# A change to a kernel

A Trainium2 kernel in raw Bass. Each change is traced through the code before it is run; then its result is given, and at the end why.

## The inputs

From the reference program:

~~~python
D_MODEL = 2048
BATCH = 1
SEQ = 512
DEPTH = 1
DEC_BATCH = 1
DEC_SEQ = 32
PAST_LEN = 512
CHUNK = 64
RMS_EPS = 1e-6
GDN_HEADS = 8
GDN_HEAD_DIM = 128
GDN_WIDTH = GDN_HEADS * GDN_HEAD_DIM
GDN_CONV = 4
GDN_CONV_DIM = 3 * GDN_WIDTH
DIFF_HEADS = 8
DIFF_HEAD_DIM = 64
DIFF_V_DIM = 2 * DIFF_HEAD_DIM
DIFF_QK_WIDTH = DIFF_HEADS * 2 * DIFF_HEAD_DIM
DIFF_WIDTH = DIFF_HEADS * DIFF_V_DIM
ATTN_BLOCK = 128
MEM_TOKENS = 256
MEM_HEADS = 4
MEM_HEAD_DIM = D_MODEL // MEM_HEADS
PEER_HEADS = 8
PEER_N_KEYS = 128
PEER_EXPERTS = PEER_N_KEYS * PEER_N_KEYS
PEER_TOPK = 16
PEER_QUERY_DIM = 256
PEER_HALF = PEER_QUERY_DIM // 2
PEER_BLOCK = 128
IN_SIZES = (GDN_CONV_DIM, GDN_WIDTH, GDN_HEADS, GDN_HEADS, DIFF_QK_WIDTH, DIFF_QK_WIDTH, DIFF_WIDTH, D_MODEL, D_MODEL)
IN_COLS = sum(IN_SIZES)
kernel_name = 'hybrid_stream_gdn_diffattn_peer_step'
~~~

The reference program's inputs, by name, type and shape:

~~~text
x_prompt: float32 [1, 512, 2048]
x_sample: float32 [1, 32, 2048]
cache_diff_k: float32 [1, 1, 512, 8, 128]
cache_diff_v: float32 [1, 1, 512, 8, 128]
state_gdn: float32 [1, 1, 8, 128, 128]
state_conv: float32 [1, 1, 3, 3072]
cache_mem_k: float32 [1, 1, 256, 4, 512]
cache_mem_v: float32 [1, 1, 256, 4, 512]
mem_prompt: float32 [1, 256, 2048]
norm_mix_g: float32 [1, 2048]
w_in: float32 [1, 2048, 11280]
gdn_conv_w: float32 [1, 4, 3072]
gdn_a_log: float32 [1, 8]
gdn_dt_bias: float32 [1, 8]
gdn_norm_g: float32 [1, 128]
diff_lambda_q1: float32 [1, 64]
diff_lambda_k1: float32 [1, 64]
diff_lambda_q2: float32 [1, 64]
diff_lambda_k2: float32 [1, 64]
diff_subln_g: float32 [1, 128]
w_branch_a: float32 [1, 1024, 2048]
w_branch_b: float32 [1, 1024, 2048]
w_out: float32 [1, 2048, 2048]
norm_cross_g: float32 [1, 2048]
norm_mem_g: float32 [1, 2048]
w_mq: float32 [1, 2048, 2048]
w_mk: float32 [1, 2048, 2048]
w_mv: float32 [1, 2048, 2048]
w_mo: float32 [1, 2048, 2048]
norm_ffn_g: float32 [1, 2048]
peer_w_q: float32 [1, 2048, 2048]
peer_sub_keys: float32 [1, 8, 2, 128, 128]
peer_u: float32 [1, 16384, 2048]
peer_v: float32 [1, 16384, 2048]
final_norm_g: float32 [2048]
~~~

## The kernel

This version passes the check below. Parts that the changes do not touch are left out, as marked.

~~~python
from contextlib import ExitStack
import numpy as np
import concourse.bass as bass
from concourse import mybir
F32 = mybir.dt.float32
F32R = mybir.dt.float32r
U32 = mybir.dt.uint32
ACT = mybir.ActivationFunctionType
ALU = mybir.AluOpType
AX = mybir.AxisListType
P = 128
D = 2048
KD = D // P
NP_, NS = 512, 32
NT = NP_ + NS
HN = NT // 2
MEM = 256
HEADS = 8
DH = 128
CH = 64
NCH = NP_ // CH
NPAD = NP_ + CH
LEVELS = 6
MH, MD = 4, 512
EPS = 1e-6
NKEY = 128
TOPK = 16
QT = 5
R = 4
TAIL = 128
ND = NT - TAIL
Q_AT = (0, 128, 256, ND, 384)
Q_TAIL = 3
GT = 32
NGT = ND // GT
QUAD = 4
LAM_INIT = 0.2
T_MV, T_MK, T_GDN, T_FILL = 0, 16, 32, 64
T_MERGE, T_OUT, T_MQ, T_MO, T_PQ = 120, 136, 152, 168, 184
N_STREAM = T_PQ
N_FILL, F_GATE = T_MERGE - T_FILL, 24
F_TILE, F_HALF, F_SLOTS = 2 * KD, KD, 4
GDN_FILL = {"c_qb": 8, "c_kv": 16, "d_gu": 4, "d_a": 26, "d_r": (8, 7, 7, 7, 7), "a_x": 4, "d_rr": 9,
            "a_vn": 5, "a_o": 4}
ATT_FILL = {"vt": 4, "a": (8, 11, 13, 16, 15), "aT": 2, "obs": 3}
GDN_UNITS, ATT_UNITS = 128, 80
# ... lines 47 to 50 left out
N_WEIGHTS = T_PQ + 16
E_ROWS, E_V, E_END = 32, 16 + 128, 16 + 128 + 128
N_BLOCKS = NKEY // 8
ROW_B, ROW_C = 16, 24
ROW_D = ROW_C + 4 * NGT
CONST = {}
# ... lines 57 to 61 left out
N_CONST = _n
SMALL = {}
# ... lines 64 to 69 left out
N_SMALL = _n
def program(nc, t):
    with ExitStack() as ctx:
        def sem(name):
            return ctx.enter_context(nc.semaphore(name))
        base = -(-nc.sbuf_base // 32) * 32
        ring = ctx.enter_context(nc.sbuf_tensor("ring", [P, R, D], F32))
        H = ctx.enter_context(nc.sbuf_tensor("H", [P, KD, NT], F32))
        BIG = 2 * KD * NT
        OAB_N = HEADS * NPAD + HEADS * NT
        arena = ctx.enter_context(nc.sbuf_tensor("arena", [P, BIG + OAB_N], F32))
        TMP_N = 7680
        tmp = ctx.enter_context(nc.sbuf_tensor("tmp", [P, TMP_N], F32))
        const = ctx.enter_context(nc.sbuf_tensor("const", [P, N_CONST], F32))
        small = ctx.enter_context(nc.sbuf_tensor("small", [P, N_SMALL], F32))
        lamb = ctx.enter_context(nc.sbuf_tensor("lamb", [P, 8], F32))
        psum = ctx.enter_context(nc.psum_tensor("psum", [P, 8, 512], F32))
        def view(buf, start, *shape):
            n = int(np.prod(shape))
            v = buf[:, start:start + n]
            if len(shape) == 2:
                v = v.rearrange("p (a b) -> p a b", a=shape[0])
            if len(shape) == 3:
                v = v.rearrange("p (a b c) -> p a b c", a=shape[0], b=shape[1])
            return v, start + n
        def cst(name, rows=P):
            o, w = CONST[name]
            return const[0:rows, o:o + w]
        def sml(name):
            o, w = SMALL[name]
            return small[:, o:o + w]
# ... lines 101 to 105 left out
        X, _ = view(arena, 0, KD, NT)
        M, _ = view(arena, KD * NT, KD, NT)
        QKV, qkv_end = view(arena, 0, 3 * HEADS, NPAD)
        OA, _ = view(arena, BIG, HEADS, NPAD)
        OB, _ = view(arena, BIG + HEADS * NPAD, HEADS, NT)
        OC, _ = view(arena, BIG, KD, NT)
# ... lines 112 to 126 left out
        NORMS = ["mem", "mix", "cross", "ffn", "final"]
        def norm_halves(name):
            return [(0, MEM)] if name == "mem" else [(0, HN), (HN, HN)]
        def norm_act(act, name, src, dst):
            m = NORMS.index(name)
            for c in range(4):
                nc.scalar.activation(dst[:, 4 * c:4 * c + 4, :], src[:, 4 * c:4 * c + 4, :],
                                     ACT.Square).then_inc(sq_ready, 1)
            act.wait_ge(ss_ready, m + 1)
            halves = norm_halves(name)
            nc.scalar.activation(root[:, 0:len(halves), 0:halves[0][1]],
                                 psum[:, 4:4 + len(halves), 0:halves[0][1]],
                                 ACT.Sqrt, bias=eps, scale=1.0 / D).then_inc(root_ready, 1)
        def norm_pe(pe, name, dst):
            m = NORMS.index(name)
            for c in range(4):
                pe.wait_ge(sq_ready, 4 * m + c + 1)
                for k in range(4 * c, 4 * c + 4):
                    for b, (o, w) in enumerate(norm_halves(name)):
                        mm = nc.tensor.matmul(psum[:, 4 + b, 0:w], ones, dst[:, k, o:o + w],
                                              start=(k == 0), stop=(k == KD - 1))
            mm.then_inc(ss_ready, 1)
        def norm_dve(dve, name, src, dst, gain, quarter=None):
            m = NORMS.index(name)
            dve.wait_ge(root_ready, m + 1)
# ... lines 152 to 164 left out
        def freed(tile):
            return tile - (N_FILL if tile >= T_MERGE else 0) - 2 - T_MK + 1
# ... lines 167 to 179 left out
        def done(off, i=None, per=None):
            off -= N_FILL if off >= T_MERGE else 0
            return off + 1 if i is None else i * per + (off + 1)
# ... lines 183 to 190 left out
        BG = arena[0:64, a_end:a_end + NPAD]
# ... lines 192 to 228 left out
        def hc(ap, w=CH):
            return ap.rearrange("p (h c) -> p h c", c=w)
        def bW(rows):
            return psum[0:rows, 6:8, :].rearrange("p b (h c) -> p (b h) c", c=DH)
# ... lines 233 to 272 left out
        def hregion(start, a, b):
            return view(H[:, :, :].rearrange("p a b -> p (a b)"), start, a, b)
# ... lines 275 to 289 left out
        AT_RING, AT_H, AT_X = 0, R * D, R * D + KD * NT
        AT_M = AT_X + KD * NT
        AT_OAB = AT_M + KD * NT
        AT_TMP = AT_OAB + OAB_N
        def placed(name, offset, shape, dt=F32R):
            v = nc.alloc_sbuf_tensor_at(name, [P] + list(shape), dt, offset=base + 4 * offset)
            return v[tuple(slice(None) for _ in range(1 + len(shape)))]
        def as_f32(ap):
            return ap.bitcast(F32)
        e_raw = [ring[:, b, :] for b in range(R)]
        e_lo = [placed(f"e_lo{b}", AT_RING + b * D, [D]) for b in range(R)]
        e_hi = [placed(f"e_hi{b}", AT_X + b * D, [D]) for b in range(2)]
# ... lines 302 to 316 left out
        last, e = view(arena, e, 1, NKEY)
        last = last[:, 0, :]
# ... lines 319 to 329 left out
        tiu = ctx.enter_context(nc.sbuf_tensor("tiu", [P, QT, 2 * TOPK], U32))
        selu = ctx.enter_context(nc.sbuf_tensor("selu", [P, 3, QT, TOPK], U32))
        eidx = ctx.enter_context(nc.sbuf_tensor("eidx", [P, P], U32))
        pk = {n: sem("peer_" + n) for n in
              "keys_in qs s sev top gexp sl slT slTe eq g gev gfree hTp hTe idx".split()}
        x_saved, x_back = sem("x_saved"), sem("x_back")
        hid, e = view(tmp, 0, 2, ND)
        slotT, e = view(tmp, e, 3, 4 * P)
        OH = []
# ... lines 339 to 344 left out
        CQ = QUAD * ND
        c_hi = [placed(f"c_hi{b}", AT_TMP + 2 * ND + 2 * b * CQ, [QUAD, ND]) for b in range(2)]
        c_lo = [placed(f"c_lo{b}", AT_TMP + 2 * ND + (2 * b + 1) * CQ, [QUAD, ND]) for b in range(2)]
        assert 2 * ND + 4 * CQ <= TMP_N
        hidv = [view(arena, BIG + 2 * b * CQ, QUAD, ND)[0] for b in range(2)]
        gatv = [view(arena, BIG + (2 * b + 1) * CQ, NGT, QUAD * GT)[0] for b in range(2)]
        assert 4 * CQ <= OAB_N
        pick_v = [view(arena, KD * NT + b * D, 1, D)[0][:, 0, :] for b in range(4)]
        Y = H[:, :, :]
        Z = M
        e_in = [sem(f"e_in{b}") for b in range(R)]
        e_rounded, e_split, e_end = sem("e_rounded"), sem("e_split"), sem("e_end")
        h_made, h_rounded, h_split = sem("h_made"), sem("h_rounded"), sem("h_split")
        q_free, hid_free, hid_ready = sem("q_free"), sem("hid_free"), sem("hid_ready")
# ... lines 359 to 361 left out
        hidv_in, gatv_in = [sem(f"hidv_in{b}") for b in range(2)], [sem(f"gatv_in{b}") for b in range(2)]
        c_ready, c_rounded, c_split = sem("c_ready"), sem("c_rounded"), sem("c_split")
        y_full, y_free, y_out = sem("y_full"), sem("y_free"), sem("y_out")
        def upto(count, reg=None, per=0):
            return count if reg is None else reg * per + count
        def tail_slots(r):
            if r < ROW_C:
                return range(0)
            if r < ROW_D:
                return range((r - ROW_C) * 3 // 2, (r - ROW_C + 1) * 3 // 2)
            done = 6 * NGT
            return range(min(TAIL, done + (r - ROW_D) * 6 // 5), min(TAIL, done + (r - ROW_D + 1) * 6 // 5))
        def tail_two(r):
            return [*tail_slots(r), *tail_slots(r + 1)]
        ROW_DOTS = max(r for r in range(NKEY) if len(tail_slots(r)))
        block = ctx.enter_context(nc.Block())
        @block.sync
        def _(sp):
# ... lines 380 to 386 left out
            def next_tile(i, k):
                return t["weights"][bass.ds(i * R + k, 1)].rearrange("o p n -> p (o n)")
            with sp.Fori(1, T_FILL // R + 1) as i:
                for k in range(R):
                    sp.wait_ge(tile_done, i * R + (k - R + 1))
                    sp.dma_start(ring[:, k, :], next_tile(i, k)).then_inc(w_full[k], 16)
            for tile in range(T_FILL + R, T_MERGE + R):
                sp.wait_ge(fill_full, 2 * (tile - R - T_FILL + 1))
                sp.dma_start(ring[:, tile % R, :], t["weights"][tile]).then_inc(w_full[tile % R], 16)
            with sp.Fori(T_MERGE // R + 1, N_STREAM // R) as i:
                for k in range(R):
                    sp.wait_ge(tile_done, i * R + (k - R + 1 - N_FILL))
                    sp.dma_start(ring[:, k, :], next_tile(i, k)).then_inc(w_full[k], 16)
            def load(n, src, reg=None, per=0):
                if reg is None and n < R:
                    sp.wait_ge(tile_done, N_STREAM - N_FILL - R + n + 1)
                else:
                    sp.wait_ge(e_end, upto(n - R + 1, reg, per))
                sp.dma_start(e_raw[n % R], src).then_inc(e_in[n % R], 16)
            def queries_and_rows(reg=None):
                for j in range(2):
                    query = t["weights"][T_PQ + j] if reg is None else \
                        t["weights"][bass.ds(reg * 2 + (T_PQ + j), 1)].rearrange("o p n -> p (o n)")
                    row = t["uT"][j] if reg is None else \
                        t["uT"][bass.ds(reg * 2 + j, 1)].rearrange("o p n -> p (o n)")
                    load(2 * j, query, reg, 4)
                    load(2 * j + 1, row, reg, 4)
            queries_and_rows()
            with sp.Fori(1, ROW_B // 2) as i:
                queries_and_rows(i)
            for r in range(ROW_B, NKEY - 8):
                load(r + 16, t["uT"][r])
            for b in range(2):
                sp.wait_ge(g_out[b], 16 * ((NGT + 1 - b) // 2))
            def load_quad(k):
                b = k % 2
                sp.wait_ge(hid_out[1], 16 * (QUAD // 2) * (k + 1))
                sp.wait_ge(hid_out[0], 16 * (QUAD // 2) * (k + 1))
                if k >= 2:
                    sp.wait_ge(c_split, k - 1)
                sp.dma_start(hidv[b], t["hid"][QUAD * k:QUAD * k + QUAD].rearrange("r p n -> p r n"))\
                    .then_inc(hidv_in[b], 16)
                sp.dma_start(gatv[b], t["gates"][:, :, QUAD * k:QUAD * k + QUAD, :].rearrange("t p r n -> p t (r n)"))\
                    .then_inc(gatv_in[b], 16)
            for k in range(2):
                load_quad(k)
            for r in range(NKEY - 8, NKEY):
                load(r + 16, t["uT"][r])
            for B in range(N_BLOCKS):
                for half in range(2):
                    for p in range(4):
                        m = 4 * B + p
                        cols = slice(half * D // 2, (half + 1) * D // 2)
                        n = E_V + 8 * B + 4 * half + p
                        sp.wait_ge(e_end, n - R + 1)
                        sp.dma_start(e_raw[n % R].rearrange("p (r n) -> p r n", r=2),
                                     t["v"][2 * m:2 * m + 2, :, cols].rearrange("r p n -> p r n"))\
                            .then_inc(e_in[n % R], 16)
                    if B < N_BLOCKS - 1:
                        load_quad(2 * B + 2 + half)
            sp.wait_ge(norm_ready, len(NORMS))
            sp.dma_start(t["y"], Z).then_inc(y_out, 16)
            sp.wait_ge(y_out, 16)
        @block.gpsimd
        def _(pool):
            nc.gpsimd.memset(xp[:, :, 0:3], 0.0).then_inc(zeroed, 1)
            for g in range(4):
                pool.wait_ge(staged, g + 1)
                pool.dma_start(t["mem_v"][:, :, g * 512:(g + 1) * 512], stage[g % 2]).then_inc(stage_out[g % 2], 16)
            for k in range(KD):
                pool.wait_ge(staged, 4 + k + 1)
                pool.dma_start(t["mem_k"][k], stage[k % 2][:, 0, 0:MEM]).then_inc(stage_out[k % 2], 16)
            pool.wait_ge(norm_ready, 2)
            nc.gpsimd.memset(QKV[:, :, NT:NPAD], 0.0)
            nc.gpsimd.memset(OA[:, :, NT:NPAD], 0.0)
            nc.gpsimd.memset(BG, 0.0)
            pool.drain().then_inc(zeroed, 1)
            pool.wait_ge(ba_done, 1)
            nc.gpsimd.memset(Sp, 0.0).then_inc(zeroed, 1)
            pool.wait_ge(conv_done, 3 * HEADS)
            pool.wait_ge(qk_done, HEADS)
            pool.dma_start(t["conv_state"], conv_out).then_inc(outs, 16)
            pool.wait_ge(s["d_s"], NCH)
            pool.dma_start(t["state_p"], Sp).then_inc(outs, 16)
            pool.wait_ge(outs, 32)
            pool.dma_start(Sp, t["state_in"]).then_inc(state_in, 16)
            pool.wait_ge(s["d_s"], NCH + 1)
            pool.dma_start(t["state_s"], Sp).then_inc(outs, 16)
            def rows_of(h):
                for j, src in enumerate((t["q_rows"], t["k_rows"], t["v_rows"])):
                    pool.dma_start(rows[h % 2][:, j, :], src[h]).then_inc(rows_in[h % 2], 16)
            def cache_of(h):
                pool.dma_start(kc, t["cache_k"][h]).then_inc(at["cache_in"], 16)
                pool.dma_start(vc, t["cache_v"][h]).then_inc(at["cache_in"], 16)
# ... lines 481 to 497 left out
            pool.dma_start(X, t["xT"]).then_inc(x_again, 16)
            with pool.Fori(0, KD // 2) as i:
                for b in range(2):
                    src = t["gate_in"][:, bass.ds(i * 2 + b, 1)].rearrange("g o p n -> p (g o) n")
                    pool.wait_ge(merged, i * 2 + (b + 1))
                    pool.dma_start(gate2[b], src).then_inc(gate_in[b], 16)
            for b in range(2):
                pool.wait_ge(stage_out[b], 16 * 10)
            with pool.Fori(0, MH) as h:
                srcs = [t["mem_k"][bass.ds(h * 4, 4)].rearrange("c p n -> p c n"),
                        t["cmem_k"][bass.ds(h * 4, 4)].rearrange("c p n -> p c n"),
                        t["mem_v"][:, :, bass.ds(h * MD, MD)],
                        t["cmem_v"][:, :, bass.ds(h * MD, MD)]]
                pool.wait_ge(ca["qfree"], h + 1)
                for dst, src in zip((mkp, mks, mvp, mvs), srcs):
                    pool.dma_start(dst, src).then_inc(ca_kv, 16)
            pool.wait_ge(x_done, 2)
            pool.dma_start(t["x_mid"], X).then_inc(x_saved, 16)
# ... lines 516 to 518 left out
            def save_hid(r, reg=None, per=0):
                dst = t["hid"][r] if reg is None else \
                    t["hid"][bass.ds(reg * per + r, 1)].rearrange("o p n -> p (o n)")
                pool.wait_ge(hid_ready, upto(r + 1, reg, per))
                pool.dma_start(dst, hid[:, r % 2, :]).then_inc(hid_out[r % 2], 16)
            with pool.Fori(0, ROW_C // 2) as i:
                for q in range(2):
                    save_hid(q, i, 2)
            pool.wait_ge(pk["idx"], 1)
            def take_u(k):
                if k >= 2:
                    pool.wait_ge(dotted, k - 1)
                pool.indirect_dma_start(pick_u[k % 2], None, t["u"], bass.IndirectOffsetOnAxis(eidx[:, k:k + 1], 0))\
                    .then_inc(u_picked[k % 2], 16)
            for r in range(ROW_C, NKEY):
                for k in tail_slots(r + 1) if r > ROW_C else tail_two(r):
                    take_u(k)
                save_hid(r)
                if r < ROW_D and r % 4 == 3:
                    g = (r - ROW_C) // 4
                    pool.wait_ge(pk["gev"], g + 1)
                    pool.dma_start(t["gates"][g], Gs[g % 2]).then_inc(g_out[g % 2], 16)
            pool.wait_ge(e_end, E_V)
            pool.dma_start(Y, t["x_mid"]).then_inc(x_back, 16)
            experts = t["v"].rearrange("r p n -> (r p) n")
            for k in range(TAIL):
# ... lines 545 to 549 left out
        def _(pe):
            pe.wait_ge(consts_in, 32)
            def wait_first(semaphore, value):
                pe.wait_ge(semaphore, value)
                pe.sem_inc(pe_turn, 1)
# ... lines 555 to 597 left out
            def fill(u, units):
                for u in range(u, u + units):
# ... lines 600 to 603 left out
                    if k == 0 and half >= 2:
                        pe.wait_ge(fill_free, half - 1)
                    b = half % 2
                    mm = nc.tensor.matmul(psum[:, b, 0:HN], ring[:, tile % R, k * P:(k + 1) * P],
# ... lines 608 to 611 left out
            def gdn_block(c, u):
# ... lines 613 to 680 left out
                pe.wait_ge(s["a_o"], one)
                nc.tensor.matmul(bG, ones, sqo, start=True, stop=True).then_inc(s["p_oss"], 1)
                return u
            pe.wait_ge(qk_done, HEADS)
# ... lines 685 to 807 left out
            pe.wait_ge(ca["oev"], 2 + 16)
            with pe.Fori(0, 4) as i:
                for k in range(4):
                    gemm_tile(pe, (i, 4, T_MO + k), OC)
            norm_pe(pe, "ffn", H)
            for k in range(KD):
                if k % 4 == 0:
                    pe.wait_ge(h_made, k // 4 + 1)
                mm = nc.tensor.transpose(psum[:, 4 + k // 4, (k % 4) * P:(k % 4 + 1) * P], H[:, k, ND:NT], ident)
                if k % 4 == 3:
                    mm.then_inc(pk["hTp"], 1)
            def split_products(n, c):
                w_hi, w_lo = e_hi[n % 2][:, c * P:(c + 1) * P], e_lo[n % R][:, c * P:(c + 1) * P]
                return (w_hi, h_hi), (w_hi, h_lo), (w_lo, h_hi)
            def query_tile(n, j, reg):
                pe.wait_ge(e_split, upto(n + 1, reg, 4))
                pe.wait_ge(q_free, upto(j + 1, reg, 2))
                for c in range(KD):
                    if reg is None and j == 0 and c % 4 == 0:
                        pe.wait_ge(h_split, c // 4 + 1)
                    for i, (w, h) in enumerate(split_products(n, c)):
                        for b in range(2):
                            mm = nc.tensor.matmul(psum[:, b, 0:HN], w, h[:, c, b * HN:(b + 1) * HN],
                                                  start=(c == 0 and i == 0), stop=(c == KD - 1 and i == 2))
                mm.then_inc(e_end, 1)
            def row_tile(n, r, reg=None, per=0, rows=0):
                pe.wait_ge(e_split, upto(n + 1, reg, per))
                pe.wait_ge(hid_free, upto(r + 1, reg, rows))
                for c in range(KD):
                    for i, (w, h) in enumerate(split_products(n, c)):
                        mm = nc.tensor.matmul(psum[:, 2 + r % 2, 0:ND], w, h[:, c, 0:ND],
                                              start=(c == 0 and i == 0), stop=(c == KD - 1 and i == 2))
                mm.then_inc(e_end, 1)
            def scores(j, reg):
                key = skT[:, j, :] if reg is None else skT[:, bass.ds(reg * 2 + j, 1), :].rearrange("p o n -> p (o n)")
                pe.wait_ge(pk["qs"], upto(j + 1, reg, 2))
                pe.wait_ge(pk["sev"], upto(j + 1, reg, 2))
                for q in range(QT):
                    rows = P if q < 4 else NS
                    out = psum[0:rows, 4 + 2 * j + q // 4, (q % 4) * P:(q % 4 + 1) * P]
                    mm = nc.tensor.matmul(out, qps[:, j, Q_AT[q]:Q_AT[q] + rows], key, start=True, stop=True)
                mm.then_inc(pk["s"], 1)
            def queries_and_rows(reg=None):
                for j in range(2):
                    query_tile(2 * j, j, reg)
                    row_tile(2 * j + 1, j, reg, 4, 2)
                    if reg is None and j == 0:
                        pe.wait_ge(pk["keys_in"], 16)
                        pe.wait_ge(pk["hTe"], 4)
                    scores(j, reg)
            queries_and_rows()
            with pe.Fori(1, ROW_B // 2) as i:
                queries_and_rows(i)
            for r in range(ROW_B, ROW_C):
                row_tile(r + 16, r)
                if r == ROW_C - 3:
                    pe.wait_ge(pk["sl"], 1)
                    for j in range(3):
                        for b, q in enumerate((0, 1, 2, 4)):
                            mm = nc.tensor.transpose(psum[:, 4 + j, b * P:(b + 1) * P], slots[:, j, q, :], ident)
                    mm.then_inc(pk["slT"], 1)
            def gate_step(step, reg=None):
                pe.wait_ge(pk["eq"], upto(step + 1, reg, 16))
                pe.wait_ge(pk["gfree"], upto(step + 1, reg, 16))
                for n in range(4):
                    mm = nc.tensor.matmul(psum[:, 4 + step % 4, n * P:(n + 1) * P], OH[step % 2][:, 1, n],
                                          OH[step % 2][:, 0, n], start=True, stop=True)
                mm.then_inc(pk["g"], 1)
            with pe.Fori(0, NGT // 2) as i:
                for q in range(8):
                    row_tile(ROW_C + q + 16, ROW_C + q, i, 8, 8)
                    for g in range(2):
                        gate_step(2 * q + g, i)
            for r in range(ROW_D - 4, ROW_D):
                row_tile(r + 16, r)
                for g in range(2):
                    gate_step(2 * (r - ROW_C) + g)
            with pe.Fori(0, (NKEY - ROW_D) // 4) as i:
                for q in range(4):
                    row_tile(ROW_D + q + 16, ROW_D + q, i, 4, 4)
            pe.wait_ge(pk["gfree"], 8 * NGT + 4)
            pe.wait_ge(hid_free, NKEY + 2)
            pe.sem_inc(y_free, 8)
            def pair_tile(half, p, reg):
                n = E_V + 4 * half + p
                quad = p // 2
                pe.wait_ge(e_split, upto(n + 1, reg, 8))
                if half == 0 and p % 2 == 0:
                    pe.wait_ge(c_split, upto(quad + 1, reg, 2))
                for d in range(8):
                    if p == 0:
                        pe.wait_ge(y_free, upto(8 * half + d + 1, reg, 16))
                    for r in range(2):
                        cols = slice((r * 8 + d) * P, (r * 8 + d + 1) * P)
                        w_hi, w_lo = e_hi[n % 2][:, cols], e_lo[n % R][:, cols]
                        for j, (w, c) in enumerate(((w_hi, c_hi), (w_hi, c_lo), (w_lo, c_hi))):
                            mm = nc.tensor.matmul(psum[:, d, 0:ND], w, c[quad][:, 2 * (p % 2) + r, :],
                                                  start=(p == 0 and r == 0 and j == 0),
                                                  stop=(p == 3 and r == 1 and j == 2))
                    if p == 3:
                        mm.then_inc(y_full, 1)
                if p == 3:
                    pe.drain().then_inc(e_end, 1)
                else:
                    mm.then_inc(e_end, 1)
            with pe.Fori(0, N_BLOCKS) as i:
                for half in range(2):
                    for p in range(4):
                        pair_tile(half, p, i)
            pe.wait_ge(tail_sum, TAIL)
            pe.wait_ge(y_free, 16 * N_BLOCKS + 4)
            for k in range(KD):
                mm = nc.tensor.transpose(psum[:, k // 4, (k % 4) * P:(k % 4 + 1) * P], ytok[:, k * P:(k + 1) * P],
                                         ident)
                if k % 4 == 3:
                    mm.then_inc(tail_T, 1)
            pe.wait_ge(y_free, 16 * N_BLOCKS + 8)
            norm_pe(pe, "final", Z)
        @block.scalar
        def _(act):
            act.wait_ge(consts_in, 32)
            act.wait_ge(mem_in, 16)
            norm_act(act, "mem", memT, hmT)
            for g in range(4):
                act.wait_ge(tile_done, T_MV + 4 * g + 4)
                if g >= 2:
                    act.wait_ge(stage_out[g % 2], 16)
                nc.scalar.activation(stage[g % 2], psum[:, 2 * (g % 2):2 * (g % 2) + 2, :], ACT.Copy)\
                    .then_inc(mv_free, 1)
                act.drain().then_inc(staged, 1)
            for n in range(KD):
                act.wait_ge(tile_done, T_MK + n + 1)
                act.wait_ge(stage_out[n % 2], 16 * (2 + n // 2))
                nc.scalar.activation(stage[n % 2][:, 0, 0:MEM], psum[:, 2 * (n % 2), 0:MEM], ACT.Copy)\
                    .then_inc(acc_free, 1)
                act.drain().then_inc(staged, 1)
            act.wait_ge(x_in, 16)
            norm_act(act, "mix", X, H)
            act.wait_ge(lam_parts, 1)
            nc.scalar.activation(lamb[:, 2:4], lamb[:, 0:2], ACT.Exp).then_inc(lam_exp, 1)
            act.wait_ge(ba_full, 1)
            act.wait_ge(zeroed, 2)
            ba = psum[:, 6:8, 0:HN]
            def halves(ap):
                return ap.rearrange("p (h n) -> p h n", n=HN)
            bgw = BG[:, 0:NT]
            dt, al = sml("dt_bias")[32:40, :], sml("a_log")[32:40, :]
            nc.scalar.activation(halves(bgw[0:8, :]), ba[0:8], ACT.Sigmoid)
            nc.scalar.activation(halves(bgt[32:40, 0:NT]), ba[32:40], ACT.Abs, bias=dt)
            nc.scalar.activation(halves(bgw[32:40, :]), ba[32:40], ACT.Relu, bias=dt).then_inc(ba_free, 1)
            act.drain()
            nc.scalar.activation(bgt[32:40, 0:NT], bgt[32:40, 0:NT], ACT.Exp, scale=-1.0)
            nc.scalar.activation(lamb[32:40, 6:7], al, ACT.Exp)
            act.drain()
            nc.scalar.activation(bgt[32:40, 0:NT], bgt[32:40, 0:NT], ACT.Ln, bias=1.0).then_inc(ba_parts, 1)
            state = sml("conv_state").rearrange("p (c n) -> p c n", n=3)
            act.wait_ge(zeroed, 1)
            with act.Fori(0, HEADS) as i:
                for j in range(3):
                    tail = state[:, bass.ds(i * 3 + j, 1), :].rearrange("p o n -> p (o n)")
# ... lines 968 to 976 left out
                    if j < 2:
# ... lines 978 to 980 left out
                        nc.scalar.activation(sqk[:, j, :], cq[:, j, :], ACT.Square).then_inc(qk_sq, 1)
                    else:
                        v = QKV[:, bass.ds(i + 2 * HEADS, 1), :].rearrange("p o n -> p (o n)")
                        nc.scalar.activation(v[:, 0:NP_], yc[:, j, 0:NP_], ACT.Silu)
# ... lines 985 to 992 left out
            def serve(u, units):
                for half in range(u // F_HALF, (u + units) // F_HALF):
                    n, b, slot = half // 2, half % 2, half % F_SLOTS
                    cols = slice(b * HN, (b + 1) * HN)
                    if n < F_GATE:
                        dst = t[("q_rows", "k_rows", "v_rows")[n % 3]][n // 3][:, cols]
                    else:
                        dst = t["gate_in"][(n - F_GATE) // KD, (n - F_GATE) % KD][:, cols]
                    act.wait_ge(fill_full, half + 1)
                    if half >= F_SLOTS:
                        act.wait_ge(fill_out[slot], 16 * (half // F_SLOTS))
                    nc.scalar.activation(fst[:, slot, :], psum[:, b, 0:HN], ACT.Copy,
                                         scale=0.125 if n < F_GATE and n % 3 == 0 else 1.0).then_inc(fill_free, 1)
                    act.wait_ge(fill_free, half + 1)
                    act.dma_start(dst, fst[:, slot, :]).then_inc(fill_out[slot], 16)
                return u + units
            def gdn_block(c, dyn, u):
# ... lines 1010 to 1089 left out
            with act.Fori(0, 4) as i:
                for k in range(4):
                    dst = M[:, bass.ds(i * 4 + k, 1), :].rearrange("p o (h n) -> p (o h) n", n=HN)
                    act.wait_ge(tile_done, done(T_MQ + k, i, 4))
                    nc.scalar.activation(dst, acc[k % 2], ACT.Copy, scale=MD ** -0.5).then_inc(acc_free, 1)
            act.drain()
            act.sem_inc(ca["oev"], 2)
# ... lines 1097 to 1123 left out
            def round_e(n, reg=None, per=0):
                act.wait_ge(e_in[n % R], upto(16 * (n // R + 1), reg, 16 * per // R))
                if reg is not None or n >= 2:
                    act.wait_ge(e_end, upto(n - 1, reg, per))
                nc.scalar.activation(e_hi[n % 2], e_raw[n % R], ACT.Copy).then_inc(e_rounded, 1)
            def query_out(n, j, reg=None):
                act.wait_ge(e_end, upto(n + 1, reg, 4))
                nc.scalar.activation(halves(qps[:, j, :]), psum[:, 0:2, 0:HN], ACT.Copy).then_inc(q_free, 1)
                act.drain().then_inc(pk["qs"], 1)
            def row_out(n, r, reg=None, per=0, rows=0):
                act.wait_ge(e_end, upto(n + 1, reg, per))
                if reg is not None or r >= 2:
                    act.wait_ge(hid_out[r % 2], upto(16 * (r // 2), reg, 8 * rows))
                nc.scalar.activation(hid[:, r % 2, :], psum[:, 2 + r % 2, 0:ND], ACT.Gelu_apprx_tanh)\
                    .then_inc(hid_free, 1)
                act.drain().then_inc(hid_ready, 1)
# ... lines 1140 to 1148 left out
            def queries_and_rows(reg=None):
                for j in range(2):
                    query_out(2 * j, j, reg)
                    round_e(2 * j + 2, reg, 4)
                    row_out(2 * j + 1, j, reg, 4, 2)
                    round_e(2 * j + 3, reg, 4)
# ... lines 1155 to 1169 left out
            def gate_out(step):
                g, k = step // 8, step % 8
                dst = Gs[g % 2][:, :, 4 * k:4 * k + 4].rearrange("p a n -> p n a")
                act.wait_ge(pk["g"], step + 1)
                if k == 0 and g >= 2:
                    act.wait_ge(g_out[g % 2], 16 * (g // 2))
                nc.scalar.activation(dst, psum[:, 4 + step % 4, :].rearrange("p (n a) -> p n a", n=4),
                                     ACT.Copy).then_inc(pk["gfree"], 1)
                if k == 7:
                    act.drain().then_inc(pk["gev"], 1)
            def round_c(k):
                act.wait_ge(c_ready, k + 1)
                if k >= 2:
                    act.wait_ge(e_end, E_V + 8 * (k // 2 - 1) + 4 + 2 * (k % 2) + 2)
                nc.scalar.activation(c_hi[k % 2], hidv[k % 2], ACT.Copy).then_inc(c_rounded, 1)
            for r in range(ROW_C, NKEY):
                row_out(r + 16, r)
# ... lines 1187 to 1207 left out
        def _(dve):
# ... lines 1209 to 1256 left out
            def over_heads(mask):
                return mask.unsqueeze(1).to_broadcast([CH, HEADS, CH])
# ... lines 1259 to 1368 left out
            with dve.Fori(0, 4) as i:
                for d in range(4):
# ... lines 1371 to 1379 left out
                    dve.drain().then_inc(merged, 1)
            def residual(first):
                with dve.Fori(0, 4) as i:
                    for k in range(4):
                        dst = X[:, bass.ds(i * 4 + k, 1), :].rearrange("p o (h n) -> p (o h) n", n=HN)
                        dve.wait_ge(tile_done, done(first + k, i, 4))
                        nc.vector.tensor_tensor(dst, dst, acc[k % 2], ALU.add).then_inc(acc_free, 1)
                dve.drain().then_inc(x_done, 1)
            dve.wait_ge(x_again, 16)
            residual(T_OUT)
            norm_dve(dve, "cross", X, H, sml("g_cross"))
            with dve.Fori(0, MH) as h:
                dve.wait_ge(ca["s"], h * 2 + 1)
                nc.vector.tensor_reduce(mst[:, 0:4], psum[:, 4:6, :].rearrange("p b (q n) -> p (b q) n", n=MEM),
                                        AX.X, ALU.max, negate=True).then_inc(ca["m"], 1)
                dve.wait_ge(ca["s"], h * 2 + 2)
                nc.vector.tensor_reduce(mst[0:NS, 4:5], psum[0:NS, 6, 0:MEM], AX.X, ALU.max, negate=True)\
# ... lines 1397 to 1409 left out
            NEG = -3.0e38
# ... lines 1411 to 1416 left out
            def split_e(n, reg=None, per=0):
                dve.wait_ge(e_rounded, upto(n + 1, reg, per))
                nc.vector.tensor_tensor(e_lo[n % R], e_raw[n % R], as_f32(e_hi[n % 2]), ALU.subtract)\
                    .then_inc(e_split, 1)
            split_e(0)
            nc.vector.memset(tv[:, 4, :], 0.0)
# ... lines 1423 to 1427 left out
            def tiles(buf, lo, hi):
                return [buf[0:P if q < 4 else NS, q, lo:hi] for q in range(QT)]
# ... lines 1430 to 1454 left out
            def candidates(i):
# ... lines 1456 to 1469 left out
                dve.drain()
            def best_of(cols):
                for q in range(QT):
                    nc.vector.max(bestv[:, q, 8:16], cwork[:, q, :])
# ... lines 1474 to 1483 left out
                dve.drain()
            def keys_of(a, cols):
                four = [P, QT, TOPK, TOPK]
                eq4 = eqb.rearrange("p (q k) j -> p q k j", q=QT)
                nc.vector.tensor_tensor(eq4, abf[:, a].unsqueeze(3).to_broadcast(four),
                                        iota[:, 0:TOPK].unsqueeze(1).unsqueeze(1).to_broadcast(four),
                                        ALU.is_equal)
                dve.drain()
                nc.vector.tensor_tensor(eq4, eq4, tif4[:, :, a, :].unsqueeze(2).to_broadcast(four), ALU.mult)
                dve.drain()
                nc.vector.tensor_reduce(slots[:, a, :, cols], eq4, AX.X, ALU.add)
                dve.drain()
            top_keys(0, 0)
            split_e(3)
            split_e(4)
            with dve.Fori(0, HEADS - 1) as i:
                cols = bass.ds(i * TOPK, TOPK)
                top_keys(i, 1)
                split_e(5, i, 4)
                candidates(i)
                split_e(6, i, 4)
                best_of(cols)
                top_keys(i, 2)
                split_e(7, i, 4)
                keys_of(0, cols)
                split_e(8, i, 4)
                keys_of(1, cols)
            cols = slice((HEADS - 1) * TOPK, HEADS * TOPK)
            top_keys(HEADS - 1, 1)
            split_e(33)
            candidates(HEADS - 1)
            split_e(34)
            best_of(cols)
            split_e(35)
            for a in range(2):
                keys_of(a, cols)
            dve.sem_inc(pk["top"], 1)
            split_e(36)
# ... lines 1522 to 1540 left out
            def one_hots(step):
                oh = OH[step % 2]
                if step >= 2:
                    dve.wait_ge(pk["g"], step - 1)
                for n in range(4):
                    tok = 4 * step + n
                    nc.vector.tensor_scalar(oh[:, 0, n], iota, slotT[:, 0, tok:tok + 1], slotT[:, 2, tok:tok + 1],
                                            ALU.is_equal, ALU.mult)
                    nc.vector.tensor_scalar(oh[:, 1, n], iota, slotT[:, 1, tok:tok + 1], None, ALU.is_equal)
                dve.drain().then_inc(pk["eq"], 1)
            def tail_dot(k):
                dve.wait_ge(u_picked[k % 2], 16 * (k // 2 + 1))
                nc.vector.scalar_tensor_tensor(out=pick_u[k % 2], in0=pick_u[k % 2], scalar=1.0, in1=Htok,
                                               op0=ALU.mult, op1=ALU.mult, accum_out=hid_t[:, k:k + 1])\
                    .then_inc(dotted, 1)
            def coefficients(k):
                b = k % 2
                for sem_in in (hidv_in, gatv_in):
                    dve.wait_ge(sem_in[b], 16 * (k // 2 + 1))
                c = hidv[b].rearrange("p r (t n) -> p t r n", t=NGT)
                nc.vector.tensor_tensor(c, c, gatv[b].rearrange("p t (r n) -> p t r n", r=QUAD), ALU.mult)\
                    .then_inc(c_ready, 1)
            def split_c(k):
                dve.wait_ge(c_rounded, k + 1)
                nc.vector.tensor_tensor(c_lo[k % 2], hidv[k % 2], as_f32(c_hi[k % 2]), ALU.subtract)\
                    .then_inc(c_split, 1)
            for r in range(ROW_C, NKEY):
                if r < ROW_D:
                    for g in range(2):
                        one_hots(2 * (r - ROW_C) + g)
                split_e(r + 17)
                if r >= NKEY - 3 and r < NKEY - 1:
                    split_c(r - (NKEY - 3))
                for k in tail_slots(r):
                    tail_dot(k)
                if r == ROW_DOTS:
                    dve.wait_ge(hid_act, 1)
                    nc.vector.tensor_tensor(coef_t, hid_t, gate_t, ALU.mult)
                    dve.drain()
                    for k in range(2):
                        coefficients(k)
            def tail_add(k):
                dve.wait_ge(v_picked[k % 4], 16 * (k // 4 + 1))
                if k == 0:
                    add = nc.vector.tensor_scalar(ytok, pick_v[0], coef_t[:, 0:1], None, ALU.mult)
                else:
                    add = nc.vector.scalar_tensor_tensor(out=ytok, in0=pick_v[k % 4], scalar=coef_t[:, k:k + 1],
                                                         in1=ytok, op0=ALU.mult, op1=ALU.add)
                dve.drain().then_inc(tail_sum, 1)
            def sums(B, half):
                for d in range(8):
                    dst = Y[:, 8 * half + d, 0:ND]
                    dve.wait_ge(y_full, 16 * B + 8 * half + d + 1)
                    nc.vector.tensor_tensor(dst, dst, psum[:, d, 0:ND], ALU.add).then_inc(y_free, 1)
            for B in range(N_BLOCKS):
                more = B < N_BLOCKS - 1
                for half in range(2):
                    for p in range(4):
                        m = 8 * B + 4 * half + p
                        if E_V + m + 1 < E_END:
                            split_e(E_V + m + 1)
                        if B and m % 8 == 0:
                            split_c(2 * B + 1)
                        if more and m % 8 == 7:
                            split_c(2 * B + 2)
                        if p == 3:
                            if m == 3:
                                dve.wait_ge(x_back, 16)
                            sums(B, half)
                        tail_add(m)
                        if more and (m % 8 == 3 or m % 8 == 4):
                            coefficients(2 * B + 2 + (m % 8) // 4)
            for c in range(4):
                dst = Y[:, 4 * c:4 * c + 4, ND:NT]
                dve.wait_ge(tail_T, c + 1)
                nc.vector.tensor_tensor(dst, dst, psum[:, c, :].rearrange("p (k n) -> p k n", k=4), ALU.add)
            dve.drain().then_inc(x_done, 1)
            norm_dve(dve, "final", Y, Z, sml("g_final"))
INPUTS = [("consts", (P, N_CONST)), ("small", (P, N_SMALL)), ("xT", (P, KD, NT)), ("memT", (P, KD, MEM)),
          ("w_ba", (P, KD, 64)), ("weights", (N_WEIGHTS, P, D)), ("uT", (NKEY, P, D)), ("u", (NKEY * P, D)),
          ("v", (NKEY, P, D)),
          ("sub_keys", (P, 2 * HEADS, NKEY)), ("state_in", (P, HEADS, DH)), ("ndist", (P, 4, NP_)),
          ("ndist_s", (NS, NT)), ("cache_k", (HEADS, P, NP_)), ("cache_v", (HEADS, P, 4, DH)),
          ("cmem_k", (KD, P, MEM)), ("cmem_v", (P, 2, D))]
OUTPUTS = [("y", (P, KD, NT)), ("k_rows", (HEADS, P, NT)), ("v_rows", (HEADS, P, NT)),
           ("mem_k", (KD, P, MEM)), ("mem_v", (P, 2, D)), ("state_p", (P, HEADS, DH)),
           ("state_s", (P, HEADS, DH)), ("conv_state", (P, HEADS, 18))]
def constants():
    c = np.zeros((P, N_CONST), np.float32)
    def put(name, a):
        o, w = CONST[name]
        a = np.asarray(a, np.float32)
        c[:a.shape[0], o:o + w] = a
    i, j = np.arange(CH)[:, None], np.arange(CH)[None, :]
    put("ident", np.eye(P))
    put("ones", np.ones((P, P)))
    put("upper", i <= j)
    put("ge", i <= j)
    put("strict", i > j)
    put("nstrict", -1.0 * (i > j))
    put("levels", np.concatenate([(i // (2 << l) == j // (2 << l)) & (i // (1 << l) % 2 == 1)
                                  & (j // (1 << l) % 2 == 0) for l in range(LEVELS)], 1))
    put("iota", np.tile(np.arange(P), (P, 1)))
    put("eps", np.full((P, 2), EPS))
    put("slopes", np.tile(2.0 ** (-8.0 * (np.arange(HEADS) + 1) / HEADS), (P, 1)))
    q, k = np.arange(NP_)[:, None], np.arange(NP_)[None, :]
    dist = np.where(k // CH <= q // CH, -np.abs(q - k), -1e30).astype(np.float32)
    qs, ks = NP_ + np.arange(NS)[:, None], np.arange(NT)[None, :]
    dist_s = np.where(ks // CH <= qs // CH, -np.abs(qs - ks), -1e30).astype(np.float32)
    return c, np.ascontiguousarray(dist.reshape(4, P, NP_).transpose(1, 0, 2)), dist_s
def tiles(w):
    K, N = w.shape
    return w.reshape(K // P, P, N // P, P).transpose(2, 1, 0, 3).reshape(N // P, P, -1)
def chunked(w):
    return w.T.reshape(w.shape[1] // P, P, w.shape[0]).transpose(1, 0, 2)
def lay_out(i):
# ... lines 1657 to 1666 left out
    stream[T_GDN + 3:T_FILL:4] = z_t
    for j, w in enumerate((dq_t, dk_t, dv_t)):
        stream[T_FILL + j:T_FILL + F_GATE:3] = w
    stream[T_FILL + F_GATE:T_FILL + F_GATE + KD] = ga_t
# ... lines 1671 to 1678 left out
    small = np.zeros((P, N_SMALL), np.float32)
    def put(name, v, rows=slice(0, P)):
        o, w = SMALL[name]
        small[rows, o:o + w] = v
# ... lines 1683 to 1687 left out
    put("g_diff", i["diff_subln_g"][0][:, None])
    put("dt_bias", i["gdn_dt_bias"][0][:, None], slice(32, 40))
    put("a_log", i["gdn_a_log"][0][:, None], slice(32, 40))
    put("lambdas", np.concatenate([i["diff_lambda_" + n][0] for n in ("q1", "k1", "q2", "k2")])[None, :])
    put("conv_w", i["gdn_conv_w"][0].reshape(4, 3, HEADS, P).transpose(3, 2, 1, 0).reshape(P, -1))
# ... lines 1693 to 1706 left out
def kernel(**inputs):
# ... lines 1708 to 1713 left out
    for name, shape in INPUTS:
# ... lines 1715 to 1717 left out
        t[name] = nc.dram_tensor("in_" + name, a.shape, F32, kind="ExternalInput").ap()
    for name, shape in OUTPUTS:
        t[name] = nc.dram_tensor("out_" + name, shape, F32, kind="ExternalOutput").ap()
    for name, shape in (("gates", (NGT, P, NKEY, GT)), ("hid", (NKEY, P, ND)), ("x_mid", (P, KD, NT)),
                        ("q_rows", (HEADS, P, NT)), ("gate_in", (2, KD, P, NT))):
        t[name] = nc.dram_tensor(name, shape, F32, kind="Internal").ap()
# ... lines 1724 to 1737 left out
~~~

## The check

Each version is built for the chip and then run in the instruction-level simulator with its race detector on. The run must end, and the outputs must be finite and agree with the reference within bounds. A version can fail by a data race, a semaphore race, a deadlock, NaN or inf, wrong values, a read of memory that it has not written, or a refusal by the build. The simulator fills memory that was never written with NaN and refuses most reads of bytes that still belong to an earlier tile.

## Change 1, to the kernel above

~~~diff
--- before.py
+++ after.py
@@ -436,7 +436,8 @@
                 for half in range(2):
                     for p in range(4):
                         m = 4 * B + p
-                        cols = slice(half * D // 2, (half + 1) * D // 2)
+                        side = half if B % 2 == 0 else 1 - half
+                        cols = slice(side * D // 2, (side + 1) * D // 2)
                         n = E_V + 8 * B + 4 * half + p
                         sp.wait_ge(e_end, n - R + 1)
                         sp.dma_start(e_raw[n % R].rearrange("p (r n) -> p r n", r=2),
@@ -888,40 +889,46 @@
             pe.wait_ge(pk["gfree"], 8 * NGT + 4)
             pe.wait_ge(hid_free, NKEY + 2)
             pe.sem_inc(y_free, 8)
-            def pair_tile(half, p, reg):
-                n = E_V + 4 * half + p
-                quad = p // 2
-                pe.wait_ge(e_split, upto(n + 1, reg, 8))
-                if half == 0 and p % 2 == 0:
-                    pe.wait_ge(c_split, upto(quad + 1, reg, 2))
-                for d in range(8):
-                    if p == 0:
-                        pe.wait_ge(y_free, upto(8 * half + d + 1, reg, 16))
-                    for r in range(2):
-                        cols = slice((r * 8 + d) * P, (r * 8 + d + 1) * P)
-                        w_hi, w_lo = e_hi[n % 2][:, cols], e_lo[n % R][:, cols]
-                        for j, (w, c) in enumerate(((w_hi, c_hi), (w_hi, c_lo), (w_lo, c_hi))):
-                            mm = nc.tensor.matmul(psum[:, d, 0:ND], w, c[quad][:, 2 * (p % 2) + r, :],
-                                                  start=(p == 0 and r == 0 and j == 0),
-                                                  stop=(p == 3 and r == 1 and j == 2))
-                    if p == 3:
-                        mm.then_inc(y_full, 1)
-                if p == 3:
-                    pe.drain().then_inc(e_end, 1)
-                else:
-                    mm.then_inc(e_end, 1)
-            with pe.Fori(0, N_BLOCKS) as i:
-                for half in range(2):
-                    for p in range(4):
-                        pair_tile(half, p, i)
+            def pair_tiles(m0, begins, ends, seg, reg=None):
+                for p in range(4):
+                    n = E_V + m0 + p
+                    first, last = begins and p == 0, ends and p == 3
+                    pe.wait_ge(e_split, upto(n + 1, reg, 16))
+                    if m0 % 8 == 0 and p % 2 == 0:
+                        pe.wait_ge(c_split, upto((m0 + 2 * p) // 4 + 1, reg, 4))
+                    for d in range(8):
+                        if first:
+                            pe.wait_ge(y_free, upto(8 * seg + d + 1, reg, 16))
+                        for r in range(2):
+                            cols = slice((r * 8 + d) * P, (r * 8 + d + 1) * P)
+                            w_hi, w_lo = e_hi[n % 2][:, cols], e_lo[n % R][:, cols]
+                            for j, (w, c) in enumerate(((w_hi, c_hi), (w_hi, c_lo), (w_lo, c_hi))):
+                                mm = nc.tensor.matmul(psum[:, d, 0:ND], w, c[p // 2][:, 2 * (p % 2) + r, :],
+                                                      start=(first and r == 0 and j == 0),
+                                                      stop=(last and r == 1 and j == 2))
+                        if last:
+                            mm.then_inc(y_full, 1)
+                    if last:
+                        pe.drain().then_inc(e_end, 1)
+                    else:
+                        mm.then_inc(e_end, 1)
+            pair_tiles(0, True, True, 0)
+            with pe.Fori(0, N_BLOCKS // 2 - 1) as i:
+                pair_tiles(4, True, False, 1, i)
+                pair_tiles(8, False, True, 1, i)
+                pair_tiles(12, True, False, 2, i)
+                pair_tiles(16, False, True, 2, i)
+            pair_tiles(8 * N_BLOCKS - 12, True, False, N_BLOCKS - 1)
+            pair_tiles(8 * N_BLOCKS - 8, False, True, N_BLOCKS - 1)
+            pair_tiles(8 * N_BLOCKS - 4, True, True, N_BLOCKS)
             pe.wait_ge(tail_sum, TAIL)
-            pe.wait_ge(y_free, 16 * N_BLOCKS + 4)
+            pe.wait_ge(y_free, 8 * N_BLOCKS + 12)
             for k in range(KD):
                 mm = nc.tensor.transpose(psum[:, k // 4, (k % 4) * P:(k % 4 + 1) * P], ytok[:, k * P:(k + 1) * P],
                                          ident)
                 if k % 4 == 3:
                     mm.then_inc(tail_T, 1)
-            pe.wait_ge(y_free, 16 * N_BLOCKS + 8)
+            pe.wait_ge(y_free, 8 * N_BLOCKS + 16)
             norm_pe(pe, "final", Z)
         @block.scalar
         def _(act):
@@ -1587,10 +1594,10 @@
                     add = nc.vector.scalar_tensor_tensor(out=ytok, in0=pick_v[k % 4], scalar=coef_t[:, k:k + 1],
                                                          in1=ytok, op0=ALU.mult, op1=ALU.add)
                 dve.drain().then_inc(tail_sum, 1)
-            def sums(B, half):
+            def sums(seg):
                 for d in range(8):
-                    dst = Y[:, 8 * half + d, 0:ND]
-                    dve.wait_ge(y_full, 16 * B + 8 * half + d + 1)
+                    dst = Y[:, 8 * (seg % 2) + d, 0:ND]
+                    dve.wait_ge(y_full, 8 * seg + d + 1)
                     nc.vector.tensor_tensor(dst, dst, psum[:, d, 0:ND], ALU.add).then_inc(y_free, 1)
             for B in range(N_BLOCKS):
                 more = B < N_BLOCKS - 1
@@ -1603,10 +1610,10 @@
                             split_c(2 * B + 1)
                         if more and m % 8 == 7:
                             split_c(2 * B + 2)
-                        if p == 3:
-                            if m == 3:
-                                dve.wait_ge(x_back, 16)
-                            sums(B, half)
+                        if m == 3:
+                            dve.wait_ge(x_back, 16)
+                        if m % 8 == 3 or m == 8 * N_BLOCKS - 1:
+                            sums((m + 5) // 8)
                         tail_add(m)
                         if more and (m % 8 == 3 or m % 8 == 4):
                             coefficients(2 * B + 2 + (m % 8) // 4)
~~~

### Trace

1. The hunks, in order.
 - Sync, `v` loads: the column half now comes from `side`, which is `half` for even B and `1 - half` for odd B. Touches `cols`, the `ring` slots `e_raw[n % R]`, DRAM `t["v"]`.
 - Tensor: `pair_tile` in a 16-trip `Fori` becomes `pair_tiles` with begins/ends flags and a segment number: one peeled call, a 7-trip `Fori` of four calls, three peeled calls. Touches PSUM banks 0 to 7, `e_split`, `c_split`, `y_free`, `y_full`, `e_end`.
 - Tensor, end: the `y_free` waits become `8 * N_BLOCKS + 12` and `8 * N_BLOCKS + 16`.
 - Vector: `sums(B, half)` becomes `sums(seg)`. Touches `Y`, `y_full`, `y_free`.
 - Vector, block loop: the `x_back` wait leaves the `p == 3` branch, and `sums` is called as `sums((m + 5) // 8)` when `m % 8 == 3` or m is 127.

2. Column order. N_BLOCKS = 128 / 8 = 16. Writing m for the running tile `8*B + 4*half + p`, tiles 0-3 load side 0, tiles 4-7 side 1, 8-11 (B=1, half 0) side 1, 12-15 side 0, 16-19 (B=2) side 0. At the end, B=15: tiles 120-123 side 1, tiles 124-127 side 0. The runs of one side are therefore 0-3, 4-11, 12-19, ..., 116-123, 124-127, which makes 17 runs. `side * D // 2` gives 0 or 1024, and `(side + 1) * D // 2` gives 1024 or 2048, so the slice keeps its width of 1024 and the destination shape is unchanged.

3. Do the PE calls follow the same runs? `pair_tiles(0, True, True, 0)` covers 0-3. Loop trip i=0 covers 4-7 and 8-11 as segment 1, then 12-15 and 16-19 as segment 2. Trip i=3 adds 48: 52-59 in segment 7, 60-67 in segment 8. Trip i=6 adds 96: 100-107 in segment 13, 108-115 in segment 14. The peeled calls start at 128-12=116, 120 and 124, with segments 15, 15 and 16. All 128 tiles appear once, and the segment parity equals the side. `upto(..., reg, 16)` on `y_free` moves by two segments of 8, which matches.

4. Slots and the e-chain. E_V = 144. `n % 2` and `n % R` are taken from the static n, while a trip adds 16 tiles, a multiple of 2 and of 4, so `e_hi` and `e_lo` keep their right buffers. `pe.wait_ge(e_split, upto(n + 1, reg, 16))` asks for the tile's own split. Each tile still gives one `e_end`, from its last matmul or the drain. A tile such as m=7 now takes the plain `mm.then_inc(e_end, 1)` path; the Trainium skill (TensorE: Matmul & The Clock Gate) says matmuls complete in program order, so the increment on the last one covers the tile.

5. Coefficient quads. Could a tile read `c_hi` before its quad is split? The wait is `(m0 + 2 * p) // 4 + 1` for m0 a multiple of 8. For m0=0: values 1 and 2. For m0=8: 3 and 4, quads 2 and 3 of block 1. For m0=16: 5 and 6, and each trip adds 4. For m0=120: 31 and 32. The second half of a block reuses quads already waited for. On the reuse side, `round_c(3)` waits `e_end` for E_V + 8*0 + 4 + 2 + 2 = E_V + 8, after tile 7, the last reader of quad 1. That closes both directions.

6. Accumulation groups. `start=(first and r == 0 and j == 0)` clears the bank at the start of each segment, and the second half of a two-half segment has `begins=False`, so it accumulates. Each of the eight banks holds one open group at a time. The Trainium skill's PSUM Buffer page makes `first_mm` clear the whole bank over the written quadrants, and no other group shares the bank here. The arithmetic on the PE side is sound.

7. `y_free` from PE's side. `pe.sem_inc(y_free, 8)` gives the initial 8. Segment 0 waits 1 to 8 and passes. Segment 1 waits `8 * 1 + d + 1`, 9 for bank 0, so it needs the first sum of the segment-0 results. With 17 segments the final total would be 8 + 136 = 144 = 8*16 + 16, and the earlier wait of 140 leaves banks 0 to 3 free. The constants at the end agree with 17 calls of `sums`.

8. `y_full` from PE's side. `if last: mm.then_inc(y_full, 1)` runs eight times per segment. After segment 0 (tile 3) `y_full` is 8. The next increment comes on tile 11, the end of segment 1.

9. Which segment does the Vector loop name? The needed mapping is m=3 to segment 0, m=11 to 1, m=19 to 2, m=123 to 15, m=127 to 16. The call is `sums((m + 5) // 8)`. For m=3: 8 // 8 = 1. For m=11: 16 // 8 = 2. For m=123: 128 // 8 = 16. For m=127: 132 // 8 = 16. So only the last call names the right segment; the first asks for segment 1 when just segment 0 is complete. Segment 0 is never requested and 16 is requested twice.

10. Following m=3 to its end. Vector has run `split_e(E_V + 4)` and passed `dve.wait_ge(x_back, 16)`. In `sums(1)`, d=0, it meets `dve.wait_ge(y_full, 8 * seg + d + 1)`, that is `y_full >= 9`. The value can reach 8 only, from tile 3. The ninth increment belongs to bank 0 of tile 11.

11. Can PE reach tile 11 with Vector stopped? PE enters `pair_tiles(4, True, False, 1, i)`. The split for tile 4 was issued before the stop, so `e_split` for it is met. With `first` true and d=0, `pe.wait_ge(y_free, 9)` follows. `y_free` is 8, and its only further printed increments are inside `sums`, after the unmet wait. Vector waits for PE's segment 1, and PE waits for Vector's first sum. Does any other engine release either? Sync and the pool contain no increment of `y_free` or `y_full` in the printed lines, and the scalar engine's printed lines have none. Both names are tied to the PE groups and to `sums`, so the cycle stands.

12. Does anything fail earlier? Up to tile 3 the PE instructions, waits and loads have the values they had before: side 0, segment 0, `c_split` 1 and 2, `y_free` 1 to 8. `x_back` is still awaited before the first write to `Y`. The parts left out around the scalar engine's late rounding do not depend on the changed lines. The wrong half `Y[:, 8 * (1 % 2) + d]` that `sums(1)` would address is never written, because the wait comes first.

13. Weighing. The serpentine order, accumulation flags, quad waits and final counts agree with each other; the segment index on Vector is one too high at m=3. Wrong sums would be the result if the waits could pass, but they cannot: `y_full >= 9` against a value of 8, and `y_free >= 9` against a value of 8, on every schedule. The forecast is a hang at the first sum of the expert output phase.

Verdict before the run: it deadlocks (chance of passing: 2 in 100).

### Result

The version deadlocked.

~~~text
DeadlockException: Deadlock detected!
simulate(): machine quiescent with 27 timeline(s) still parked — deadlock:
  core 0 I-11088: parked on SemWait { wait: SyncWait { sync_type: semaphore, id: 254, ant_name: Some("y_free"), wait_mode: sem_ge_reg, wait_value: None, wait_reg: Some("PE_tmp_11085") }, receive_overhead_ns: 29 }
  core 0 I-15351: parked on SemWait { wait: SyncWait { sync_type: semaphore, id: 225, ant_name: Some("e_end"), wait_mode: sem_ge_imm, wait_value: Some(149), wait_reg: None }, receive_overhead_ns: 8 }
  core 0 I-18983: parked on SemWait { wait: SyncWait { sync_type: semaphore, id: 253, ant_name: Some("y_full"), wait_mode: sem_ge_imm, wait_value: Some(9), wait_reg: None }, receive_overhead_ns: 7 }
[cut]
~~~

## Trying a fix

Steps 9 to 11 found it: `y_full` parked at 9 is bank 0 of `sums(1)`, requested at m=3. The `y_free` park fits the Tensor wait for 9, although its register value is not printed; `e_end` 149 follows from unfinished tile 4. The index needs `(m + 4) // 8`.

~~~diff
--- before.py
+++ after.py
@@ -1614,5 +1614,5 @@
                             dve.wait_ge(x_back, 16)
                         if m % 8 == 3 or m == 8 * N_BLOCKS - 1:
-                            sums((m + 5) // 8)
+                            sums((m + 4) // 8)
                         tail_add(m)
                         if more and (m % 8 == 3 or m % 8 == 4):
~~~

The new index gives 0 at m=3, 1 at m=11, 15 at m=123 and 16 at m=127, so each segment is summed once, after its own `y_full` counts and into the matching half of `Y`. The final `y_free` is 8 + 17 * 8 = 144, as the last wait needs. `c_split` and `e_end` counts also agree. The remaining risk is a fault after tile 3 that the hang hid, perhaps in left-out lines. Chance of passing: 93 in 100.

The patched version passed the check.

The patched version passed, so the whole run now ends with agreeing outputs in the simulator; it was not run on a chip. The patch cures the fault: one index changes, no wait is added, and the column order and merged segments stay. "The index needs `(m + 4) // 8`" is too narrow: adding any of 1 to 4 gives the same segments at every call.

## Why change 1 failed

The rule comes from the code: `sums(seg)` may add bank d only after PE has raised `y_full` to `8 * seg + d + 1`, and PE reopens that bank only after the matching `y_free`. Before the change both engines counted from the same block and half, `16 * B + 8 * half + d + 1` on Vector, so the indexes agreed.

A chip would hang too (not run): these are semaphore waits that nothing can satisfy, the first cause of hangs the Trainium skill's "Debugging Trainium Hangs" lists.

The trace in hindsight. The forecast was right, and by the true cause; steps 9 to 11 decided it. Step 12 leans on left-out scalar lines, and step 5 uses `round_c`, whose calls are left out. The first result shows that nothing stopped the run before the first sum. The patched version keeps the column order, the accumulation flags, the quad waits and the end counts, and it passed, so the run bears out what steps 2 to 7 claim of these, for the simulator.

To carry over. When accumulation groups are regrouped across loop blocks, tabulate the group index that the consumer computes at its first, middle and last calls against the index the producer has closed by then; one index too high, with a free count going back, makes a cycle when the producer cannot close the later group until the earlier one is freed.
